# A change to a kernel

A Trainium2 kernel in Tile. Each change is traced through the code before it is run; then its result is given, and at the end why.

## The inputs

From the reference program:

~~~python
D_MODEL = 1024
BATCH = 1
SEQ = 256
DEPTH = 2
N_A = DEPTH // 2
N_B = DEPTH - N_A
N_DENSE = (DEPTH + 1) // 2
N_MOE = DEPTH // 2
GLA_HEADS = 4
GLA_DK = D_MODEL // 2 // GLA_HEADS
GLA_DV = D_MODEL // GLA_HEADS
GLA_QK = GLA_HEADS * GLA_DK
GLA_V = GLA_HEADS * GLA_DV
GLA_GATE_RANK = 16
GLA_GATE_NORM = 16.0
GLA_CHUNK = 64
GLA_IN = 2 * GLA_QK + GLA_V + GLA_GATE_RANK + GLA_V
SB_HEADS = 8
SB_HEAD_DIM = D_MODEL // SB_HEADS
SB_BLOCK = 128
FFN_DIM = 2816
N_EXPERTS = 8
TOP_K = 2
EXPERT_DIM = 3584
RMS_EPS = 1e-6
CTX_LEN = 256
GRID_W = 64
N_EVEN = (DEPTH + 1) // 2
N_ODD = DEPTH // 2
A_GROUPS = 4
A_GROUP_DIM = 128
A_WIDTH = A_GROUPS * A_GROUP_DIM
A_CHUNK = 128
B_HEADS = 4
B_HEAD_DIM = 128
B_WIDTH = B_HEADS * B_HEAD_DIM
B_CONV = 3
GDN_CHUNK = 64
AB_SPLITS = (A_WIDTH, 2 * A_WIDTH, 2 * A_WIDTH + 3 * B_WIDTH, 2 * A_WIDTH + 4 * B_WIDTH,
             2 * A_WIDTH + 4 * B_WIDTH + 2 * B_HEADS)
AB_IN = 2 * A_WIDTH + 4 * B_WIDTH + 4 * B_HEADS
C_HEADS = 8
def setup_inputs(seed=0):
    out = dict(first_inputs(seed))
    for name, value in second_inputs(seed + 1).items():
        if name != "x":
            out[name + "_2"] = value
    return out
def setup_inputs(seed=0):
    import zlib
    import numpy as np
    out = dict(_drawn_inputs(seed))
    spreads = {}
    factors = {'ada_b_2': 2.747,
     'norm1_g_2': 4.412,
     'norm2_g_2': 3.21,
     'a_ln_g_2': 8.0,
     'a_ln_b_2': 24.552,
     'b_norm_g_2': 8.0,
     'mla_q_norm_g_2': 8.0,
     'mla_kv_norm_g_2': 8.0,
     'final_g_2': 8.034}
    for name, (base, spread) in spreads.items():
        noise = np.random.default_rng([zlib.crc32(name.encode()), seed]).standard_normal(out[name].shape)
        drawn = base * np.exp(spread * noise) if base else spread * noise
        out[name] = __import__('jax').numpy.asarray(drawn.astype(out[name].dtype))
    for name, factor in factors.items():
        out[name] = (out[name] * factor).astype(out[name].dtype)
    return out
~~~

## The kernel

This version passes the check below. Parts that the changes do not touch are left out, as marked.

~~~python
from contextlib import ExitStack
import numpy as np
import concourse.bass as bass
import concourse.tile as tile
from concourse import mybir
F32 = mybir.dt.float32
F32R = mybir.dt.float32r
BF16 = mybir.dt.bfloat16
I32 = mybir.dt.int32
U32 = mybir.dt.uint32
AF = mybir.ActivationFunctionType
ALU = mybir.AluOpType
AX = mybir.AxisListType
PSUM = bass.MemoryType.PSUM
DRAM = bass.MemoryType.DRAM
P = 128
D = 1024
KD = D // P
T = 256
EPS = 1e-6
FFN = 2816
FT = FFN // P
EDIM = 3584
# ... lines 24 to 30 stand in the diff
    same = (r // 64) == (c // 64)
    f = np.float32
    out = {}
    out["ident"] = np.eye(P, dtype=f)
    out["up_incl"] = ((r <= c) & same).astype(f)
    out["lo_incl"] = ((r >= c) & same).astype(f)
    out["up_strict"] = ((r < c) & same).astype(f)
    out["lo_strict"] = ((r > c) & same).astype(f)
    out["neg_lo"] = -(r > c).astype(f)
    out["strict_up"] = (r < c).astype(f)
    out["iota"] = np.broadcast_to(np.arange(P, dtype=f)[None, :], (P, P))
    off, parts, o = {}, [], 0
    for k, v in out.items():
        off[k] = (o, v.shape[1])
        o += v.shape[1]
        parts.append(v)
    return np.ascontiguousarray(np.concatenate(parts, axis=1)).astype(f), off
CONSTS, COFF = _consts()
def _late():
    f = np.float32
    r = np.arange(P)[:, None]
    c = np.arange(P)[None, :]
    same = (r // 64) == (c // 64)
    out = np.zeros((3, P, 512), f)
    out[0, :, :P] = ((r <= c) & same) / 16.0
    out[0, :, P:T] = ((r > c) & same) / 16.0
    rot = np.zeros((P, P), f)
# ... lines 58 to 62 left out
    row = np.repeat(np.arange(T // 64, dtype=f), 64)
# ... lines 64 to 75 left out
def pack_params(inp):
    parts, off, o = [], {}, 0
    def add(name, v):
        nonlocal o
        off[name] = (o, v.shape[1])
# ... lines 81 to 87 left out
    return np.ascontiguousarray(np.concatenate(parts, axis=1)), off
def pack_wide(inp):
    ln_g = np.broadcast_to(inp["a_ln_g_2"].reshape(1, 512), (P, 512))
    ln_b = np.broadcast_to(inp["a_ln_b_2"].reshape(1, 512), (P, 512))
    bs = np.broadcast_to(inp["a_bs_2"].reshape(1, 512), (P, 512))
    ws = inp["a_ws_2"][0].transpose(2, 0, 1).reshape(P, 512)
    return np.ascontiguousarray(np.concatenate([ln_g, ln_b, bs, ws], axis=1))
def pack_gate(inp):
    return np.ascontiguousarray(np.concatenate([inp["gla_w_gate_up"][0], inp["gla_b_gate"]], axis=0))
def fm(x):
    return np.ascontiguousarray(x.reshape(x.shape[0], -1, P).transpose(2, 1, 0))
WEIGHT_NAMES = (
    "gla_w_in", "gla_w_out", "sb_w_kv", "sb_w_q", "sb_w_out", "ffn_w_gate", "ffn_w_up", "ffn_w_down", "moe_w_gate",
    "moe_w_up", "moe_w_down", "ada_w_2", "ab_w_in_2", "ab_w_out_2", "mla_w_in_2", "mla_w_uq_2", "mla_w_ukv_2",
    "mla_w_out_2", "ffn_w_up_2", "ffn_w_down_2",
)
PAR_COLS = sum(n for _, n in COLS) + KD * NE + 16
class Weights:
    def __init__(self):
        self.at, self.items, self.size = {}, [], 0
    def chunk(self, name, lead, k0, kc, cols):
        key = (name, lead, k0, kc, tuple(cols))
        if key not in self.at:
            n = kc * sum(b - a for a, b in cols)
            self.at[key] = (self.size, n)
            self.items.append(key)
            self.size += P * n
        return self.at[key]
    def pack(self, inp):
        out = np.empty(self.size, np.float32)
# ... lines 118 to 123 stand in the diff
            c = 0
            for a, b in cols:
# ... lines 126 to 131 stand in the diff
        self.u = [K.unit(dt, name) for _ in range((nk * w + 511) // 512)]
# ... lines 133 to 173 stand in the diff
        self.wp = ctx.enter_context(tc.tile_pool(name="wp", bufs=2))
        self.tp = ctx.enter_context(tc.tile_pool(name="tp", bufs=6))
        self.up = ctx.enter_context(tc.tile_pool(name="up", bufs=units))
        self.dp = ctx.enter_context(tc.tile_pool(name="dp", bufs=1, space=DRAM))
# ... lines 178 to 184 stand in the diff
        cst = self.cp.tile([P, CONSTS.shape[1]], F32, name="cst")
        par = self.cp.tile([P, PAR_COLS], F32, name="par")
        self.cst, self.par = cst, par
        self.c = {k: cst[:, o:o + w] for k, (o, w) in COFF.items()}
        self.pc, o = {}, 0
        for name, n in COLS + [("wr", KD * NE), ("dtb", 8), ("alog", 8)]:
            self.pc[name] = par[:, o:o + n]
            o += n
        self.ident = self.c["ident"]
        self.ones = self.cp.tile([P, P], F32, name="ones")
        nc.vector.memset(self.ones, 1.0)
    def consts(self):
        nc, a = self.nc, self.a
        nc.sync.dma_start(self.par, a["par"])
        self.wr = self.pc["wr"]
        w = self.wr.rearrange("p (k e) -> p k e", k=KD)
        nc.vector.tensor_mul(w, w, self.pc["ffn_norm"][:, 8:16, None].to_broadcast([P, KD, NE]))
    def nm(self, s):
        self.n += 1
        return f"{s}_{self.n}"
    def unit(self, dt=F32, name="u"):
        return self.up.tile([P, 512], dt, name=self.nm(name), tag="u")
    def tmp(self, w=512, dt=F32, tag="t", bufs=None):
        return self.tp.tile([P, w], dt, name=self.nm(tag), tag=tag, bufs=bufs)
    def small(self, w):
        return self.tp.tile([P, 16], F32, name=self.nm("sm"), tag="sm", bufs=16)[:, :w]
    def psm(self):
        return self.pm.tile([P, 512], F32, name=self.nm("mm"), tag="mm")
    def psx(self):
        return self.px.tile([P, 512], F32, name=self.nm("ax"), tag="ax")
    def mm(self, out, lhsT, rhs, start=True, stop=True):
        self.nc.tensor.matmul(out, lhsT, rhs, start=start, stop=stop)
    def mm3(self, out, lh, ll, rh, rl, start, stop):
# ... lines 218 to 233 stand in the diff
        return [raw[:, i:min(i + step, n)] for i in range(0, n, step)]
    def weights(self, name, lead, k0, kc, cols, background=True):
        c = sum(b - a for a, b in cols)
        wh, wl = [], []
        raws = self.raw(name, lead, k0, kc, cols)
        while raws:
            part, w = [], 0
# ... lines 241 to 248 stand in the diff
                    self.pool_lo -= 1
                    self.nc.scalar.activation(h_, raw, AF.Copy)
                    self.nc.gpsimd.tensor_sub(l_, raw, h_.bitcast(F32))
                else:
                    self.split(h_, l_, raw)
            wh += [hi[:, i:i + c] for i in range(0, w, c)]
            wl += [lo[:, i:i + c] for i in range(0, w, c)]
        if background and self.bg is not None:
            self.bg_step()
        return wh, wl
    def bg_step(self):
        self.bg_credit += self.bg_rate
        while self.bg is not None and self.bg_credit >= 1.0:
            self.bg_credit -= 1.0
            if next(self.bg, None) is None:
                self.bg = None
    def bg_finish(self):
        if self.bg is not None:
            for _ in self.bg:
                pass
            self.bg = None
    def split(self, hi, lo, src):
        self.nc.scalar.activation(hi, src, AF.Copy)
        self.nc.vector.tensor_sub(lo, src, hi.bitcast(F32))
    def lin_w(self, w, K, c0, ncol, rhs, N, evict, cw=256, m0=0, k_off=0, parts=1):
        kc = max(1, min(K, CH // cw))
        for c in range(0, ncol, cw):
            cc = min(cw, ncol - c)
            ms = [(m, min(P, cc - m)) for m in range(0, cc, P)]
            pss = [self.psm() for _ in ms]
            for k0 in range(0, K, kc):
                kn = min(kc, K - k0)
                wh, wl = self.weights(*w, k_off + k0, kn, [(c0 + c, c0 + c + cc)])
# ... lines 282 to 291 left out
    def lin_x(self, w, K, c0, ncol, lhs, tiles, evict):
        for c in range(0, ncol, 512):
            pss = [self.psm() for _ in range(tiles)]
            for k0 in range(0, K, 4):
                kn = min(4, K - k0)
                wh, wl = self.weights(*w, k0, kn, [(c0 + c, c0 + c + 512)])
                for t in range(tiles):
                    for k in range(kn):
                        lh, ll = lhs(k0 + k, t)
                        self.mm(pss[t], lh, wh[k], start=k0 + k == 0, stop=False)
                        self.mm(pss[t], ll, wh[k], start=False, stop=False)
                        self.mm(pss[t], lh, wl[k], start=False, stop=k0 + k == K - 1)
            for t in range(tiles):
                evict(t, c, pss[t])
    def sums(self, groups, w):
        n = len(groups)
        ps = self.psx()
        for g, xs in enumerate(groups):
            for i, x in enumerate(xs):
                sq = self.tmp()[:, :w]
# ... lines 312 to 317 left out
    def square(self, x):
        nc = self.nc
        sq = [self.tmp() for _ in x.u]
# ... lines 321 to 330 left out
    def stream_sums(self, squares):
        n = len(squares)
        with self.tc.high_priority(offset=self.hp):
            ps = self.psx()
            for s, square in enumerate(squares):
                sq = square()
# ... lines 337 to 342 left out
        with self.tc.high_priority(offset=self.hp):
            return self.rsqrt(self.stream_sums([lambda x=x: self.square(x) for x in xs]), D, EPS)
    def stream_rows(self, rs, s=0):
        with self.tc.high_priority(offset=self.hp):
# ... lines 347 to 357 left out
        for _ in range(3):
# ... lines 359 to 367 left out
    def row(self, out, col, mat):
        self.mm(out, col.to_broadcast([P, P]), mat)
    def rows(self, rs, n, w, g):
        ps = self.psx()
# ... lines 372 to 380 left out
    def norm_block(self, k, x, rs, w, g, sh, hi, lo, full, eng=None):
# ... lines 382 to 402 left out
    def norm1(self, x, gain):
        dst = (FMT(self, KD, T, F32R, "h"), FMT(self, KD, T, F32R, "l"))
# ... lines 405 to 414 left out
    def token_scale(self, x):
# ... lines 416 to 418 left out
        cols = self.rstd[:, 2 * self.nts - 2:2 * self.nts]
        rows = self.unit(name="rows")[:, :T]
        ps = self.stream_rows(rs)
# ... lines 422 to 424 left out
    def norm_mod(self, streams, l, i):
        N = T * len(streams)
# ... lines 427 to 436 left out
    def block2_context(self, stage, ks=()):
        nc = self.nc
        if stage == 0:
            self.cx = self.load("cx")
            return
        if stage == 1:
            self.csq = sq = [self.unit(name="sq") for _ in self.cx.u]
            for i, (q, u) in enumerate(zip(sq, self.cx.u)):
                nc.scalar.activation(q, u, AF.Square)
                if i > 0:
                    nc.gpsimd.tensor_add(sq[0], sq[0], q)
            nc.gpsimd.tensor_add(sq[0][:, :T], sq[0][:, :T], sq[0][:, T:])
        if stage == 2:
            self.h = FMT(self, KD, 2 * T, F32R, "h"), FMT(self, KD, 2 * T, F32R, "l")
            self.crows = self.unit(name="rows")[:, :T]
            ps = self.psx()
            for t in range(2):
                self.mm(ps[:, t:t + 1], self.csq[0][:, t * P:(t + 1) * P], self.ones[:, 0:1], start=t == 0, stop=t == 1)
            self.csq = None
            nc.scalar.activation(self.crows, self.rows(self.rsqrt(ps[:, :2], D, EPS), 1, T, 0), AF.Copy)
        if stage == 3:
            for k in ks:
                t = self.unit(name="ct")[:, :T]
                self.norm_block(k, self.cx(k), self.crows, T, lambda k: self.gain[0][:, 1, 0, k:k + 1],
                                lambda k: self.m(0, 1, 0)[:, k:k + 1], lambda k: self.h[0](k, 0, T),
                                lambda k: self.h[1](k, 0, T), lambda k: t, nc.gpsimd)
# ... lines 463 to 469 left out
        with self.tc.high_priority(offset=self.hp):
# ... lines 471 to 496 left out
    def gla(self, x):
        nc, pc = self.nc, self.pc
        W = ("gla_w_in", 0)
# ... lines 500 to 504 left out
        hh, hl = self.scaled(x, pc["attn_norm"][:, 0:8])
        scale = []
# ... lines 507 to 513 left out
        lhs = lambda k, t: (hh(k, t * P, t * P + P), hl(k, t * P, t * P + P))
        self.lin_w(W, KD, 2048, 16, rhs, T, ev_glr)
        rows, cols = scale
# ... lines 517 to 590 left out
        sq = [self.tmp() for _ in range(4)]
# ... lines 592 to 600 left out
        for h in range(4):
            row = self.rows(rs, 4, T, h)
# ... lines 603 to 610 left out
    def ffn1(self, x):
        nc, pc = self.nc, self.pc
        hh, hl = self.scaled(x, pc["ffn_norm"][:, 0:8])
        rows, cols = self.token_scale(x)
        rhs = lambda k: (hh(k), hl(k))
        fh, fl = FMT(self, FT, T, F32R, "fh"), FMT(self, FT, T, F32R, "fl")
        sg = {}
# ... lines 618 to 630 left out
    def stick(self, x):
# ... lines 632 to 635 left out
        rows, cols = self.token_scale(x)
# ... lines 637 to 647 left out
        W = T + P
# ... lines 649 to 652 left out
        for h in range(8):
# ... lines 654 to 659 left out
            nc.scalar.activation(es[h], es[h], AF.Exp, scale=-1.0)
        bias = self.small(2)
        nc.vector.tensor_scalar(bias[:, 0:1], es[7][:, 0:1], 0.0, 1.0, op0=ALU.mult, op1=ALU.add)
        for h in range(8):
            nc.scalar.activation(es[h], es[h], AF.Ln, bias=bias[:, 0:1])
        nc.vector.tensor_scalar(bias[:, 1:2], es[7][:, 0:1], 0.0, None, op0=ALU.mult)
        for h in range(8):
            s, lb = es[h], ws[h]
            nc.vector.scalar_tensor_tensor(s, lb, 0.0, s, op0=ALU.max, op1=ALU.add)
# ... lines 669 to 674 left out
            nc.vector.tensor_add(lb, ls[:, :W], lb)
            nc.scalar.activation(lb, lb, AF.Exp, bias=bias[:, 1:2])
            nc.vector.tensor_mul(diag(lb), diag(lb), mb)
        self.lin_x(KV, KD, D, D, lambda k, t: (kh(k, t * P, t * P + P), kl(k, t * P, t * P + P)), 2,
                   lambda t, c, ps: nc.vector.tensor_scalar(v[t, c // 512], ps, cols[:, t:t + 1], None, op0=ALU.mult))
        for h in range(8):
            o = self.psx()
            cs = slice((h % 4) * P, (h % 4) * P + P)
            w = ws[h]
            self.mm(o[:, :T], v[0, h // 4][:, cs], w[:, :T], start=True, stop=False)
            self.mm(o[:, P:T], v[1, h // 4][:, cs], w[:, T:W], start=False, stop=True)
            self.split(oh(h), ol(h), o[:, :T])
        self.lin_w(("sb_w_out", 0), KD, 0, D, lambda k: (oh(k), ol(k)), T, self.resid(x))
    def moe(self, x):
# ... lines 689 to 698 stand in the diff
        two = lambda w: self.small(2 * w).rearrange("p (t c) -> p t c", t=2)
        v8, fi, g, g0, g1 = (two(w) for w in (8, 8, 4, 1, 1))
        i8 = self.tp.tile([P, 16], U32, name=self.nm("i8"), tag="i8", bufs=1).rearrange("p (t c) -> p t c", t=2)
        lgT = self.psx()
        for k in range(KD):
            self.mm(lgT[:NE, :T], wr[:, k, :], x(k), start=k == 0, stop=k == KD - 1)
        sums = self.stream_sums([lambda: self.square(x)])
        with tc.high_priority(offset=self.hp):
            lg = self.tmp()[:NE, :T]
            nc.vector.tensor_copy(lg, lgT[:NE, :T])
            lt = self.psx()
            for t in range(2):
                nc.tensor.transpose(lt[:, t * NE:(t + 1) * NE], lg[:, t * P:(t + 1) * P], self.ident[:NE, :NE])
            lg = two(8)
            nc.vector.tensor_copy(lg, lt[:, :2 * NE].rearrange("p (t e) -> p t e", t=2))
        self.block2_context(0)
        for k in range(KD):
            nc.scalar.activation(xg(k), x(k), AF.Copy, scale=gain[:, k:k + 1])
        with tc.high_priority(offset=self.hp):
            rs = self.rsqrt(sums, D, EPS)
# ... lines 719 to 725 left out
        io = self.c["iota"][:, None, :NE].to_broadcast([P, 2, NE])
        oh = [two(8), two(8)]
        for i in range(2):
            nc.vector.tensor_tensor(oh[i], io, fi[:, :, i:i + 1].to_broadcast([P, 2, NE]), op=ALU.is_equal)
        nc.vector.tensor_add(M, oh[0], oh[1])
        su = self.c["strict_up"]
        ps = self.psx()
        self.mm(ps[:, 0:16], su, M.rearrange("p t e -> p (t e)"), start=True, stop=False)
        self.mm(ps[:, 8:16], self.ones, M[:, 0, :], start=False, stop=True)
        nc.vector.tensor_copy(pos, ps[:, 0:16].rearrange("p (t e) -> p t e", t=2))
        nc.vector.tensor_scalar(g[:, :, 2], g[:, :, 1], 1.0, None, op0=ALU.add)
        nc.vector.reciprocal(g[:, :, 3], g[:, :, 2])
        nc.vector.tensor_mul(g[:, :, 1], g[:, :, 1], g[:, :, 3])
        nc.vector.tensor_mul(oh[0], oh[0], g[:, :, 3:4].to_broadcast([P, 2, NE]))
        nc.vector.tensor_mul(oh[1], oh[1], g[:, :, 1:2].to_broadcast([P, 2, NE]))
        nc.vector.tensor_add(G, oh[0], oh[1])
        for t in range(2):
            for c in range(2):
                ps = self.psm()
                for k in range(4):
                    nc.tensor.transpose(ps[:, k * P:(k + 1) * P], xg(4 * c + k, t * P, t * P + P), self.ident)
                nc.scalar.activation(hth[t, c], ps, AF.Copy, scale=rs[:, t:t + 1])
                nc.vector.scalar_tensor_tensor(htl[t, c], ps, rs[:, t:t + 1], hth[t, c].bitcast(F32),
                                               op0=ALU.mult, op1=ALU.subtract)
# ... lines 750 to 870 stand in the diff
        for k in range(KD):
            nc.scalar.activation(x(k), x(k), AF.Copy, scale=gain[:, k:k + 1])
        row = self.stream_rows(rs)[:, None, :].to_broadcast([P, 2, T])
        for u in x.u:
            u = u.rearrange("p (k t) -> p k t", k=2)
            nc.vector.tensor_mul(u, u, row)
    def ada(self):
        nc, pc = self.nc, self.pc
        cT = self.cp.tile([P, KD, 32], F32, name="cT")
        nc.vector.memset(cT, 0.0)
        nc.scalar.activation(cT[:, :, 0], pc["c_2"], AF.Silu)
        nc.scalar.activation(cT[:, :, 1], pc["c_ctx_2"], AF.Silu)
        self.mod = [self.cp.tile([P, 2, 48], F32, name=f"mod{l}") for l in range(2)]
        self.gain = [self.cp.tile([P, 2, 2, 8], F32, name=f"gain{l}") for l in range(2)]
        for l in range(2):
            bias = pc["ada_b_2"][:, l * 48:(l + 1) * 48]
            for g in range(3):
                acc = self.psx()
                for k in range(KD):
                    w, = self.raw("ada_w_2", l, k, 1, [(g * 2048, (g + 1) * 2048)])
                    for c in range(4):
                        self.nc.tensor.matmul(acc[32 * c:32 * c + 32, :], cT[:, k, :], w[:, c * 512:(c + 1) * 512],
                                              start=k == 0, stop=k == KD - 1, tile_position=(0, 32 * c))
                    yield True
                sb = self.tmp()
                nc.scalar.activation(sb, acc, AF.Copy)
                ps = self.psx()
                for q in range(4):
                    nc.tensor.transpose(ps[:, q * P:(q + 1) * P], sb[:, q * P:(q + 1) * P], self.ident)
# ... lines 900 to 914 left out
        nc.scalar.activation(out, ps, AF.Copy, scale=w(1))
# ... lines 916 to 926 left out
    def conv_ffn(self, l, streams):
        nc = self.nc
        N = T * len(streams)
# ... lines 930 to 935 left out
        per = FT // nh
        for hf in range(nh):
            fh, fl = FMT(self, per, N, F32R, "fh"), FMT(self, per, N, F32R, "fl")
            sg = {}
# ... lines 940 to 951 left out
            for c in range(f0, f1, 256):
                cc = min(256, f1 - c)
                parts = len(streams) if c == 0 else 1
# ... lines 955 to 971 left out
    def ab_mixer(self, cx, lat):
# ... lines 973 to 977 left out
        W, WO = ("ab_w_in_2", 0), ("ab_w_out_2", 0)
        ab = self.unit(name="ab")[:16]
        self.lin_w(W, KD, 3072, 16, rhs, N, lambda m, ps: nc.vector.tensor_copy(ab, ps), parts=2)
        G = self.gdn_gates(ab)
# ... lines 982 to 988 left out
        for hp in range(2):
            for i in range(3):
                self.lin_w(W, KD, 1024 + 512 * i + 256 * hp, 256, rhs, N, ev_qkv, m0=4 * i + 2 * hp,
                           parts=2 - hp)
        for hp in range(2):
# ... lines 994 to 1004 left out
        sg = [self.unit(name="sg") for _ in range(4)]
        self.lin_w(W, KD, 2560, 512, rhs, N, lambda m, ps: nc.scalar.activation(sg[m], ps, AF.Silu))
        hold = [self.wp.tile([P, CH], F32R, name=self.nm("ya"), tag="raw", bufs=RAWB) for _ in range(2)]
        ya = lambda k: tuple(t[:, k * N:(k + 1) * N] for t in hold)
# ... lines 1009 to 1011 left out
        yb = []
        out = lambda K, src, k_off: self.lin_w(WO, K, 0, D, src, N, self.gate_resid(streams, 0, 2), k_off=k_off)
        for hp in range(2):
# ... lines 1015 to 1022 left out
    def out2(self, w, rhs, k0, streams, l, j):
        wh, wl = self.weights(*w, k0, 2, [(0, D)])
# ... lines 1025 to 1036 left out
    def a_mixer(self, h):
        nc = self.nc
        W, N = ("ab_w_in_2", 0), 2 * T
# ... lines 1040 to 1043 left out
        def ev_v(t, c, ps):
            y = vn[t] = self.unit(name="vn")
            nc.scalar.activation(y, ps, AF.Gelu)
            st, mv = self.small(6), self.small(2)
# ... lines 1048 to 1066 left out
    def gdn_gates(self, ab):
        nc, pc = self.nc, self.pc
        cp = self.cp
        ps = self.psx()
# ... lines 1071 to 1079 left out
        nc.scalar.activation(e, e, AF.Exp, scale=-1.0)
# ... lines 1081 to 1092 left out
        ps = self.psx()
# ... lines 1094 to 1111 left out
        ps = self.psx()
# ... lines 1113 to 1117 left out
    def gdn_start(self, G):
        cut = lambda u: u.rearrange("p (q c) -> p q c", q=16)
# ... lines 1120 to 1122 left out
        out["ge"] = self.cp.tile([P, 8, 8], F32, name="ge")
# ... lines 1124 to 1133 left out
        tiles = [slice(t * P, (t + 1) * P) for t in range(4)]
        ss, pk = self.small(8), []
        for g, (_, kT, _) in enumerate(qkv):
# ... lines 1137 to 1150 left out
        for g, (_, _, vT) in enumerate(qkv):
# ... lines 1152 to 1157 left out
    def gdn_a(self, h, qkv, G, out):
# ... lines 1159 to 1163 left out
        tiles = [slice(t * P, (t + 1) * P) for t in range(4)]
# ... lines 1165 to 1181 left out
            nc.vector.tensor_copy(out["ge"][:, dh, :], eg.rearrange("p (c i) -> p c i", i=64)[:, :, 0 if d else 63])
# ... lines 1183 to 1185 left out
        ps = self.psx()
        for cs in tiles:
            nc.tensor.transpose(ps[:, cs], kt[:, cs], self.ident)
        kn = self.unit(name="kn")
        nc.scalar.activation(kn, ps, AF.Copy)
        kk, kq = self.psx(), self.psx()
        for cs in tiles:
            self.mm(kk[:, cs], kn[:, cs], kn[:, cs])
        for cs in tiles:
            self.mm(kq[:, cs], kn[:, cs], qT[:, cs])
        hs = slice(h * 4, h * 4 + 4)
# ... lines 1197 to 1206 left out
        for d, E in enumerate(Es):
            at = self.unit(name="at")
            nc.vector.tensor_mul(at, kq, E)
            out[d, h] += (at,)
    def gdn_solve(self, G, out):
# ... lines 1212 to 1214 left out
        D, A, V = hold[:, :1024], hold[:, 1024:], hold[:, :1024]
        q = lambda x: x.rearrange("p (q c) -> p c q", c=32)
        n = lambda x: x.rearrange("p (r c) -> p r c", c=32)
        lo = D[:, :512].rearrange("p (q c) -> p q c", c=32)
# ... lines 1219 to 1221 left out
        A = n(A)
# ... lines 1223 to 1225 left out
        V = n(V)
# ... lines 1227 to 1245 left out
    def gdn_b(self, hp, ch, pre, sg):
# ... lines 1247 to 1251 left out
        yb = []
# ... lines 1253 to 1273 left out
                    s2 = self.tp.tile([P, P], F32, name=self.nm("GS"), tag="GS", bufs=8)
# ... lines 1275 to 1277 left out
                        nc.vector.scalar_tensor_tensor(s2, S[c], pre["ge"][:, d * 4 + h, n:n + 1], ps[:, :P],
                                                       op0=ALU.mult, op1=ALU.add)
# ... lines 1280 to 1288 left out
        for g, o in enumerate(os):
            h = 2 * hp + g
            row = self.rows(rs, 2, 512, g)
# ... lines 1292 to 1300 left out
    def gdn_wy(self, h, G, pre):
        nc = self.nc
        four = lambda ps: ps.rearrange("p (t c) -> p t c", t=4)
        tiles = [slice(t * P, (t + 1) * P) for t in range(4)]
# ... lines 1305 to 1307 left out
        hs = slice(h * 4, h * 4 + 4)
# ... lines 1309 to 1353 left out
        ps = self.psx()
# ... lines 1355 to 1371 left out
        with self.tc.high_priority(offset=self.hp):
# ... lines 1373 to 1380 left out
    def mla(self, cx, lat):
        nc, pc = self.nc, self.pc
        N = 2 * T
# ... lines 1384 to 1387 left out
        W = ("mla_w_in_2", 0)
# ... lines 1389 to 1393 left out
        self.rot, self.cs = self.unit(name="rot"), self.unit(name="cs")
# ... lines 1395 to 1397 left out
        wh, wl = self.weights(*W, 0, KD, [(640, 704), (640, 704)])
        ps = self.psm()
# ... lines 1400 to 1404 left out
        kd, ks = self.unit(F32R, "kd"), self.unit(F32R, "ks")
# ... lines 1406 to 1410 left out
        with self.tc.high_priority(offset=self.hp):
# ... lines 1412 to 1414 left out
        with self.tc.high_priority(offset=self.hp):
            nc.vector.tensor_scalar(rq, rq, float(192 ** -0.5), None, op0=ALU.mult)
        kn = [(self.unit(F32R, "kh"), self.unit(F32R, "kl")) for _ in range(8)]
        v = {}
        for hg in range(2):
            b = [hg * D + 256 * i for i in range(4)]
            wh, wl = self.weights("mla_w_ukv_2", 0, 0, 2, [(i, i + P) for i in b] + [(i + P, i + 256) for i in b])
# ... lines 1422 to 1442 left out
        def project(hp):
            b = hp * 384
            wh, wl = self.weights("mla_w_uq_2", 0, 0, 3, [(b, b + 128), (b + 192, b + 320), (b + 128, b + 192),
# ... lines 1446 to 1465 left out
        def attend(hp):
            for hd in (2 * hp, 2 * hp + 1):
                pT = FMT(self, 4, T, F32R, "ph"), FMT(self, 4, T, F32R, "pl")
                half = slice(64 * (hd % 2), 64 * (hd % 2) + 64)
                for qt in range(2):
# ... lines 1471 to 1485 left out
                    for i in range(2):
                        hi, lo = (f.u[i].rearrange("p (t q) -> p t q", t=2)[:, :, r[0]:r[1]] for f in pT)
# ... lines 1488 to 1496 left out
        for hp in range(1, 4):
# ... lines 1498 to 1519 left out
        cx = self.cx
# ... lines 1521 to 1535 left out
    inp = {k: np.ascontiguousarray(v) for k, v in inputs.items()}
# ... lines 1537 to 1543 left out
    a["wts"] = nc.dram_tensor("in_wts", (total,), F32, kind="ExternalInput").ap()
    a["out"] = nc.dram_tensor("out_x", (P, KD, T), F32, kind="ExternalOutput").ap()
    wts = Weights()
# ... lines 1547 to 1554 left out
~~~

## The check

Each version is built for the chip and then run in the instruction-level simulator with its race detector on. The run must end, and the outputs must be finite and agree with the reference within bounds. A version can fail by a data race, a semaphore race, a deadlock, NaN or inf, wrong values, a read of memory that it has not written, or a refusal by the build. The simulator fills memory that was never written with NaN and refuses most reads of bytes that still belong to an earlier tile. Tile gives a tile its slot at its first write; tiles of one tag take their slots in the order in which the code first writes them, while other ready work may be reordered; a deadlock over slots is found when the kernel is built. The race detector takes semaphore waits and drains, with what follows from them, as order. Queue order serves between TensorE's matmuls and transposes, except in the row-tile case below; on another engine it does not order a compute instruction's write after an earlier compute instruction's read, whatever the distance. It also counts as data races, when nothing orders them, two engines on one PSUM bank and 32-partition quadrant, reads included; two matmuls from different row tiles of one tiling mode into one bank and quadrant; and two Pool instructions in which different Q7 cores both read or both write the same 16 partitions, the cores being counted from each operand's start partition. A wait on an engine's compute instruction covers its earlier compute instructions. Most reads of SBUF or PSUM bytes last written under another tensor's name are refused, padding included.

## Change 1, to the kernel above

~~~diff
--- before.py
+++ after.py
@@ -24,7 +24,10 @@
 NE = 8
 CH = 2048
 SUB = 1024
-RAWB, HIB = 4, 4
+RAWB, HLB = 4, 4
+GS = 32
+CAPS = (96, 64, 96, 64, 96, 64, 96, 64)
+RANKS = (0, 7, 1, 6, 2, 5, 3, 4)
 def _consts():
     r = np.arange(P)[:, None]
     c = np.arange(P)[None, :]
@@ -118,6 +121,9 @@
         for key in self.items:
             name, lead, k0, kc, cols = key
             o, n = self.at[key]
+            if name == "experts":
+                out[o:o + P * n] = self.expert(inp, lead).ravel()
+                continue
             w = inp[name][lead]
             w = w.reshape(-1, P, w.shape[-1])[k0:k0 + kc]
             dst = out[o:o + P * n].reshape(P, kc, -1)
@@ -126,6 +132,26 @@
                 dst[:, :, c:c + b - a] = w[:, :, a:b].transpose(1, 0, 2)
                 c += b - a
         return out
+    def experts(self):
+        at = [self.chunk("experts", e, 0, 1, [(0, 3 * D * EDIM // P)])[0] for e in range(NE)]
+        return at[0], at[1] - at[0]
+    def expert(self, inp, e):
+        gate, up = (inp[n][0, e].reshape(KD, P, EDIM) for n in ("moe_w_gate", "moe_w_up"))
+        parts = []
+        for a, w, kc in steps():
+            for k0 in range(0, KD, kc):
+                parts.append(np.stack([m[k0:k0 + kc, :, o:o + w] for m in (gate, up) for o in (a, a + w)], axis=1)
+                             .transpose(2, 0, 1, 3).reshape(P, CH))
+        down = inp["moe_w_down"][0, e].reshape(-1, 2, P, D)
+        parts += [m.transpose(1, 0, 2).reshape(P, CH) for m in down]
+        return np.stack(parts)
+def steps():
+    out, a = [], 0
+    while a < EDIM:
+        w = min(512, (EDIM - a) // 2)
+        out.append((a, w, CH // (4 * w)))
+        a += 2 * w
+    return out
 class FMT:
     def __init__(self, K, nk, w, dt=F32, name="f"):
         self.w, self.nk = w, nk
@@ -133,41 +159,37 @@
     def __call__(self, k, a=0, b=None):
         u, o = divmod(k * self.w, 512)
         return self.u[u][:, o + a:o + (self.w if b is None else b)]
-def moe_order():
-    gate_up = lambda e, c: [(w, (0, e), k, 4, [(c * 512, c * 512 + 512)]) for w in ("moe_w_gate", "moe_w_up") for k in (0, 4)]
-    down = lambda e, c: [("moe_w_down", (0, e), k, 2, [(0, D)]) for k in (4 * c, 4 * c + 2)]
-    C, out = EDIM // 512, []
-    for e in range(NE):
-        last = e == NE - 1
-        for c in range(C):
-            out += gate_up(e, c)
-            if last and c > 0:
-                out += down(e, c - 1)
-        for c in range(C - 1 if last else 0, C):
-            out += down(e, c)
-    return out
 class Ahead:
-    def __init__(self, K):
-        self.K, self.order, self.loaded, self.used = K, moe_order(), [], 0
-    def in_units(self, i):
-        return (i - 3) % 8 < 4 if i < 126 else i < 250 and i % 7 < 3
-    def depth(self, i):
-        return 8 if i < 126 else 7 if i < 250 else 4
+    def __init__(self, K, off, homes=10, depth=10):
+        self.K, self.off, self.loaded, self.used = K, off, [], 0
+        self.homes, self.depth = homes, depth
+        self.n = K.wts.experts()[1] // (P * CH)
     def fill(self, n):
-        while len(self.loaded) < min(n, len(self.order)):
-            self.loaded.append(self.K.raw(*self.order[len(self.loaded)], units=self.in_units(len(self.loaded))))
-        return [r for q in self.loaded if q for r in q]
-    def next(self, key):
+        K = self.K
+        while len(self.loaded) < min(n, NE * self.n):
+            i = len(self.loaded)
+            p, c = divmod(i, self.n)
+            o = self.off[p] + c * P * CH
+            src = K.a["wts"][bass.ds(o, P * CH)].rearrange("(p n) -> p n", p=P)
+            home = (i + self.homes - 8) % self.homes
+            if home > 1:
+                t = K.wp.tile([P, CH], F32, name=K.nm("raw"), tag="raw" if home % 2 else "hl", bufs=RAWB if home % 2 else HLB)
+                K.nc.sync.dma_start(t, src)
+                blocks = [t[:, j * 512:(j + 1) * 512] for j in range(CH // 512)]
+            else:
+                blocks = [K.unit(name="raw") for _ in range(CH // 512)]
+                for j, u in enumerate(blocks):
+                    K.nc.sync.dma_start(u, src[:, j * 512:(j + 1) * 512])
+            self.loaded.append(blocks)
+        return [b for q in self.loaded if q for b in q]
+    def next(self):
         i = self.used
-        assert self.order[i] == key
         self.used += 1
-        self.K.ahead = None
-        self.fill(i + self.depth(i))
-        self.K.ahead = self
+        self.fill(i + self.depth)
         out, self.loaded[i] = self.loaded[i], None
         return out
 class Kern:
-    def __init__(self, ctx, tc, wts, a, units=53):
+    def __init__(self, ctx, tc, wts, a, units=45):
         self.ctx, self.tc, self.nc, self.a, self.wts = ctx, tc, tc.nc, a, wts
         nc = self.nc
         self.cp = ctx.enter_context(tc.tile_pool(name="cp", bufs=1))
@@ -178,7 +200,6 @@
         self.pm = ctx.enter_context(tc.tile_pool(name="pm", bufs=4, space=PSUM))
         self.px = ctx.enter_context(tc.tile_pool(name="px", bufs=4, space=PSUM))
         self.n = self.nts = self.pool_lo = 0
-        self.ahead = None
         self.rstd = self.cp.tile([P, 8], F32, name="rstd")
         self.hp = 150
         self.bg = None
@@ -218,16 +239,9 @@
         self.mm(out, lh, rh, start=start, stop=False)
         self.mm(out, lh, rl, start=False, stop=False)
         self.mm(out, ll, rh, start=False, stop=stop)
-    def raw(self, name, lead, k0, kc, cols, units=False):
-        if self.ahead is not None:
-            return self.ahead.next((name, lead, k0, kc, cols))
+    def raw(self, name, lead, k0, kc, cols):
         o, n = self.wts.chunk(name, lead, k0, kc, cols)
         src = self.a["wts"][o:o + P * n].rearrange("(p n) -> p n", p=P)
-        if units:
-            raw = [self.unit(name="raw") for _ in range(n // 512)]
-            for i, u in enumerate(raw):
-                self.nc.sync.dma_start(u, src[:, i * 512:(i + 1) * 512])
-            return raw
         raw = self.wp.tile([P, CH], F32, name=self.nm("raw"), tag="raw", bufs=RAWB)
         self.nc.sync.dma_start(raw[:, :n], src)
         step = n // kc * max(1, SUB * kc // n)
@@ -241,8 +255,8 @@
             while raws and w + raws[0].shape[1] <= SUB:
                 part.append((raws[0], w))
                 w += raws.pop(0).shape[1]
-            hi = self.wp.tile([P, SUB], F32R, name=self.nm("whi"), tag="whi", bufs=HIB)[:, :w]
-            lo = self.wp.tile([P, SUB], F32R, name=self.nm("wlo"), tag="wlo", bufs=HIB)[:, :w]
+            hl = self.wp.tile([P, 2 * SUB], F32R, name=self.nm("whl"), tag="hl", bufs=HLB)
+            hi, lo = hl[:, :w], hl[:, SUB:SUB + w]
             for raw, o in part:
                 h_, l_ = (t[:, o:o + raw.shape[1]] for t in (hi, lo))
                 if self.pool_lo:
@@ -689,10 +703,11 @@
         nc, pc, tc = self.nc, self.pc, self.tc
         hth = {(t, c): self.unit(F32R, "hth") for t in range(2) for c in range(2)}
         htl = {(t, c): self.unit(F32R, "htl") for t in range(2) for c in range(2)}
-        rt = self.cp.tile([P, 3, 2, NE], F32, name="route")
-        M, G, pos = rt[:, 0], rt[:, 1], rt[:, 2]
-        cnt = self.small(2)
-        cnti = self.cp.tile([P, 1], I32, name="cnti")
+        rt = self.cp.tile([P, NE, NE], F32, name="route")
+        M, G, pos, cnt, begin = rt[:, 0:2], rt[:, 2:4], rt[:, 4:6], rt[:, 6], rt[:, 7]
+        io8 = self.c["iota"][:, :NE]
+        first, stride = self.wts.experts()
+        nc.vector.tensor_scalar(begin, io8, float(stride), None, op0=ALU.mult)
         xg = FMT(self, KD, T)
         wr = self.wr.rearrange("p (k e) -> p k e", k=KD)
         gain = pc["ffn_norm"][:, 8:16]
@@ -750,121 +765,177 @@
         ps = self.psx()
         for t in range(2):
             self.mm(ps[:, :NE], self.ones, M[:, t, :], start=t == 0, stop=t == 1)
-        nc.vector.tensor_reduce(cnt[:, 0:1], ps[:, :NE], axis=AX.X, op=ALU.max)
-        nc.vector.tensor_copy(cnti, cnt[:, 0:1])
+        nc.vector.tensor_copy(cnt, ps[:, :NE])
+        srt, place = self.sort(rt, io8, cnt)
         self.mark("experts")
-        ahead = Ahead(self)
-        held = ahead.fill(7)
-        n = nc.values_load(cnti[0:1, 0:1], min_val=0, max_val=2 * P,
-                           skip_runtime_bounds_check_because="a count of 256 tokens is at most 256")
-        with tc.If(n > P):
-            self.experts(P, x, hth, htl, M, G, pos)
-            for u in [rt[:, 0, 0]] + self.cx.u + held:
+        ahead = Ahead(self, [first] * NE)
+        held = ahead.fill(8)
+        n = nc.values_load(place[0:1, NE:NE + 1], min_val=-2 * P, max_val=2 * P,
+                           skip_runtime_bounds_check_because="a count of 256 tokens less a capacity")
+        begins = [first] + [first + nc.values_load(place[0:1, r:r + 1], engines=[mybir.EngineType.SP], min_val=0,
+                                                   max_val=(NE - 1) * stride,
+                                                   skip_runtime_bounds_check_because="one of eight experts' begins")
+                            for r in RANKS[1:]]
+        ahead.off = begins
+        with tc.If(n > 0):
+            self.experts(x, hth, htl, srt, Ahead(self, begins, 2, 3), 0)
+            self.experts(x, hth, htl, srt, Ahead(self, begins, 2, 3), 1)
+            for u in [rt[:, 0]] + self.cx.u + held:
                 nc.vector.tensor_copy(u[:, :1], u[:, :1])
-        self.ahead = ahead
-        self.experts(0, x, hth, htl, M, G, pos)
-        self.ahead = None
-    def experts(self, base, x, hth, htl, M, G, pos):
+        self.experts(x, hth, htl, srt, ahead)
+    def sort(self, rt, io8, cnt):
+        nc = self.nc
+        sq = lambda t: t[:, :NE * NE].rearrange("p (a b) -> p a b", a=NE)
+        key, rank, worst = self.small(NE), self.small(NE), self.small(NE)
+        nc.vector.scalar_tensor_tensor(key, cnt, float(NE), io8, op0=ALU.mult, op1=ALU.subtract)
+        nc.vector.tensor_scalar(key[:, 0:1], key[:, 0:1], 8192.0, None, op0=ALU.add)
+        gt, R = sq(self.tmp()), sq(self.tmp())
+        nc.vector.tensor_tensor(gt, key[:, None, :].to_broadcast([P, NE, NE]),
+                                key[:, :, None].to_broadcast([P, NE, NE]), op=ALU.is_gt)
+        nc.vector.tensor_reduce(rank, gt, axis=AX.X, op=ALU.add)
+        nc.vector.tensor_tensor(R, io8[:, :, None].to_broadcast([P, NE, NE]),
+                                rank[:, None, :].to_broadcast([P, NE, NE]), op=ALU.is_equal)
+        pick = self.tmp().rearrange("p (a r e) -> p a r e", a=NE, r=NE)
+        nc.vector.tensor_mul(pick, rt[:, :, None, :].to_broadcast([P, NE, NE, NE]),
+                             R[:, None, :, :].to_broadcast([P, NE, NE, NE]))
+        srt = self.cp.tile([P, NE, NE], F32, name="sorted")
+        nc.vector.tensor_reduce(srt, pick, axis=AX.X, op=ALU.add)
+        place = self.cp.tile([P, NE + 1], I32, name="place")
+        nc.vector.tensor_copy(place[:, :NE], srt[:, 7])
+        cap = self.small(NE)
+        for r in range(NE):
+            if r == 0 or CAPS[RANKS.index(r)] != CAPS[RANKS.index(r - 1)]:
+                nc.vector.memset(cap[:, r:], float(CAPS[RANKS.index(r)]))
+        nc.vector.tensor_sub(worst, srt[:, 6], cap)
+        nc.vector.tensor_reduce(key[:, 0:1], worst, axis=AX.X, op=ALU.max)
+        nc.vector.tensor_copy(place[:, NE:], key[:, 0:1])
+        return srt, place
+    def experts(self, x, hth, htl, srt, ahead, over=None):
+        caps = CAPS if over is None else (CAPS[0],) * NE
+        base = [0 if over is None else CAPS[p] + over * CAPS[0] for p in range(NE)]
+        todo = {(6, 0): (1,), (6, 1): (2,)}
+        for k in range(0, KD, 2):
+            todo[divmod(27 + k // 2, 4)] = (3, [k, k + 1])
+        sets = ([0], [1, 2, 3], [4, 5], [6, 7]) if over is None else [[p, p + 1] for p in range(0, NE, 2)]
+        nxt = None
+        for i, places in enumerate(sets):
+            if nxt is None:
+                with self.tc.high_priority(offset=self.hp if over is None else 0):
+                    nxt = self.gather(places, caps, base, hth, htl, srt)
+            cur, nxt = nxt, None
+            for p in places:
+                last = p == places[-1] and i + 1 < len(sets)
+                for s in self.expert(x, *cur[p], ahead):
+                    if over is None and (p, s) in todo:
+                        self.block2_context(*todo[p, s])
+                    if s == 3 and last:
+                        nxt = self.gather(sets[i + 1], caps, base, hth, htl, srt)
+    def expert(self, x, slots, xg, pT, ahead):
+        nc = self.nc
+        groups = slots // GS
+        ge = lambda g: slice(g * GS, g * GS + GS)
+        hT = []
+        for s, (a, w, kc) in enumerate(steps()):
+            pss = [self.psm() if g < 2 else self.psx() for g in range(groups)]
+            for k0 in range(0, KD, kc):
+                blocks = ahead.next()
+                for k in range(k0, k0 + kc):
+                    for g in range(groups):
+                        for q in range(4):
+                            o = ((k - k0) * 4 + q) * w
+                            self.nc.tensor.matmul(pss[g][q * GS:(q + 1) * GS, :w], xg[:, k, ge(g)],
+                                                  blocks[o // 512][:, o % 512:o % 512 + w], start=k == 0,
+                                                  stop=k == KD - 1, tile_position=(0, q * GS))
+            nb, hs = w // P, [None] * groups
+            for g in range(groups):
+                sg, ht = self.tmp()[64:, :w], self.tmp()[64:, :w]
+                nc.scalar.activation(sg, pss[g][:64, :w], AF.Silu)
+                nc.vector.tensor_mul(ht, pss[g][64:, :w], sg)
+                if g % 2 == 0:
+                    pt, u = self.psx(), self.unit(name="hT")
+                    n = min(groups - g, 2) * nb * 64
+                at = (g % 2) * nb * 64
+                for b in range(nb):
+                    nc.tensor.transpose(pt[:, at + b * 64:at + b * 64 + 64], ht[:, b * P:(b + 1) * P],
+                                        self.ident[64:, 64:])
+                if g % 2 or g == groups - 1:
+                    if g < 2:
+                        nc.scalar.activation(u[:, :n], pt[:, :n], AF.Copy)
+                    else:
+                        nc.vector.tensor_copy(u[:, :n], pt[:, :n])
+                hs[g] = u[:, at:at + nb * 64]
+            for c in range(2):
+                for b in range(nb):
+                    hT.append([h[:, b * 64 + c * GS:b * 64 + c * GS + GS] for h in hs])
+            yield s
+        ya, yb = self.psm(), self.psx() if groups > 2 else None
+        y = [(ya, ya, yb)[g][:, (g % 2) * 256:(g % 2) * 256 + 256] for g in range(groups)]
+        for k0 in range(0, EDIM // P, 2):
+            blocks = ahead.next()
+            for k in range(k0, k0 + 2):
+                for g in range(groups):
+                    for q in range(4):
+                        o = (k - k0) * D + q * 256
+                        self.nc.tensor.matmul(y[g][q * GS:(q + 1) * GS], hT[k][g],
+                                              blocks[o // 512][:, o % 512:o % 512 + 256], start=k == 0 and g != 1,
+                                              stop=k == EDIM // P - 1 and (g != 0), tile_position=(0, q * GS))
+        Y = [self.unit(name="Y") for _ in range(2)]
+        for g in range(groups):
+            for q in range(4):
+                dst, src = Y[q // 2][ge(g), (q % 2) * 256:(q % 2) * 256 + 256], y[g][q * GS:(q + 1) * GS]
+                if q % 2:
+                    nc.scalar.activation(dst, src, AF.Copy)
+                else:
+                    nc.vector.tensor_copy(dst, src)
+        for i, u in enumerate(x.u):
+            ps = self.psx()
+            for q in range(2):
+                m = 2 * i + q
+                self.mm(ps[:, q * T:(q + 1) * T], Y[m // 4][:slots, (m % 4) * P:(m % 4 + 1) * P], pT[:slots])
+            nc.vector.tensor_add(u, ps, u)
+        yield len(steps())
+    def gather(self, places, caps, base, hth, htl, srt):
         nc = self.nc
         io = self.c["iota"]
-        if base:
-            io = self.tmp()[:, :P]
-            nc.vector.tensor_scalar(io, self.c["iota"], float(base), None, op0=ALU.add)
-        steps = {(6, 0): (1,), (6, 2): (2,)}
-        for k in range(KD):
-            steps[divmod(45 + k, 7)] = (3, [k])
-        if base == 0:
-            with self.tc.high_priority(offset=self.hp):
-                nxt = self.gather(0, io, hth, htl, M, G, pos)
-        for e in range(NE):
-            j = e % 2
-            if j == 0:
-                if base:
-                    nxt = self.gather(e, io, hth, htl, M, G, pos)
-                xh, xl, pT, gs = nxt
-            lhs = lambda k, t: (xh(k, j * P, j * P + P), xl(k, j * P, j * P + P))
-            y, hs, chunks = [None, None], {}, EDIM // 512
-            inter = base != 0 or e == NE - 1
-            def down(c):
-                if c == 0:
-                    y[:] = self.psm(), self.psm()
-                for k0 in (4 * c, 4 * c + 2):
-                    wh, wl = self.weights("moe_w_down", (0, e), k0, 2, [(0, D)])
-                    for kk in range(2):
-                        k = k0 + kk
-                        lh, ll = (h_[:, (k % 4) * P:(k % 4 + 1) * P] for h_ in hs[c])
-                        st, sp = k == 0, k == EDIM // P - 1
-                        for hf in range(2):
-                            cs = slice(hf * 512, hf * 512 + 512)
-                            self.mm(y[hf], lh, wh[kk][:, cs], start=st, stop=False)
-                            self.mm(y[hf], ll, wh[kk][:, cs], start=False, stop=False)
-                            self.mm(y[hf], lh, wl[kk][:, cs], start=False, stop=sp)
-                hs.pop(c)
-            for c in range(chunks):
-                sg, ht = self.tmp(), self.tmp()
-                self.lin_x(("moe_w_gate", (0, e)), KD, c * 512, 512, lhs, 1,
-                           lambda t, cc, ps: nc.scalar.activation(sg, ps, AF.Silu))
-                self.lin_x(("moe_w_up", (0, e)), KD, c * 512, 512, lhs, 1,
-                           lambda t, cc, ps: nc.vector.tensor_mul(ht, ps, sg))
-                ps = self.psx()
-                for k in range(4):
-                    nc.tensor.transpose(ps[:, k * P:(k + 1) * P], ht[:, k * P:(k + 1) * P], self.ident)
-                hs[c] = self.unit(F32R, "eh"), self.unit(F32R, "el")
-                self.split(*hs[c], ps)
-                if inter and c > 0:
-                    down(c - 1)
-                if base == 0 and (e, c) in steps:
-                    self.block2_context(*steps[e, c])
-            if base == 0 and j == 1 and e + 1 < NE:
-                nxt = self.gather(e + 1, io, hth, htl, M, G, pos)
-            for c in range(chunks - 1 if inter else 0, chunks):
-                down(c)
-            yh = [self.unit(F32R, "yh") for _ in range(2)]
-            yl = [self.unit(F32R, "yl") for _ in range(2)]
-            for hf in range(2):
-                nc.scalar.activation(yh[hf], y[hf], AF.Copy, scale=gs[:, j:j + 1])
-                nc.vector.scalar_tensor_tensor(yl[hf], y[hf], gs[:, j:j + 1], yh[hf].bitcast(F32),
-                                               op0=ALU.mult, op1=ALU.subtract)
-            for i, u in enumerate(x.u):
-                ps = self.psx()
-                for q in range(2):
-                    m = 2 * i + q
-                    ms = slice((m % 4) * P, (m % 4) * P + P)
-                    o = ps[:, q * T:(q + 1) * T]
-                    self.mm(o, yh[m // 4][:, ms], pT[:, j * T:(j + 1) * T], start=True, stop=False)
-                    self.mm(o, yl[m // 4][:, ms], pT[:, j * T:(j + 1) * T], start=False, stop=True)
-                nc.vector.tensor_add(u, ps, u)
-    def gather(self, e, io, hth, htl, M, G, pos):
-        nc = self.nc
-        xh, xl = FMT(self, KD, T, F32R, "xh"), FMT(self, KD, T, F32R, "xl")
-        pr = self.unit(F32R, "pr").rearrange("p (t s) -> p t s", t=2)
-        for t in range(2):
-            for q in range(2):
-                nc.vector.tensor_scalar(pr[:, t, q * P:(q + 1) * P], io, pos[:, t, e + q:e + q + 1],
-                                        M[:, t, e + q:e + q + 1], op0=ALU.is_equal, op1=ALU.mult)
-        for k in range(KD):
+        n = sum(caps[p] for p in places)
+        at = {p: sum(caps[q] for q in places if q < p) for p in places}
+        pr = self.unit(F32R, "pr")[:, :2 * n].rearrange("p (t s) -> p t s", t=2)
+        pg = self.unit(name="pg")[:, :2 * n].rearrange("p (t s) -> p t s", t=2)
+        for p in places:
+            r, c = RANKS[p], caps[p]
+            pos = srt[:, 4:6, r:r + 1]
+            if base[p]:
+                pos = self.small(2)[:, :, None]
+                nc.vector.tensor_scalar(pos, srt[:, 4:6, r:r + 1], -float(base[p]), None, op0=ALU.add)
+            for dst, row in ((pr, 0), (pg, 2)):
+                for t in range(2):
+                    nc.vector.tensor_scalar(dst[:, t, at[p]:at[p] + c], io[:, :c], pos[:, t], srt[:, row + t, r:r + 1],
+                                            op0=ALU.is_equal, op1=ALU.mult)
+        xg = self.wp.tile([P, KD * 224], F32, name=self.nm("xg"), tag="xg", bufs=2)[:, :KD * n]
+        xg = xg.rearrange("p (k s) -> p k s", k=KD)
+        per = 512 // n
+        for k0 in range(0, KD, per):
+            kn = min(per, KD - k0)
             ps = self.psx()
-            ks = slice((k % 4) * P, (k % 4) * P + P)
-            for i, src in enumerate((hth, htl)):
-                for t in range(2):
-                    self.mm(ps[:, i * T:(i + 1) * T], src[t, k // 4][:, ks], pr[:, t, :], start=t == 0, stop=t == 1)
-            nc.scalar.activation(xh(k), ps[:, :T], AF.Copy)
-            nc.vector.tensor_copy(xl(k), ps[:, T:])
-        pT = self.unit(F32R, "pT")
-        gs = self.small(2)
-        psg = self.psx()
-        for q in range(2):
+            for k in range(k0, k0 + kn):
+                ks = slice((k % 4) * P, (k % 4) * P + P)
+                for i, src in enumerate((hth, htl)):
+                    for t in range(2):
+                        self.mm(ps[:, (k - k0) * n:(k - k0 + 1) * n], src[t, k // 4][:, ks], pr[:, t, :],
+                                start=i == 0 and t == 0, stop=i == 1 and t == 1)
+            nc.scalar.activation(xg[:, k0:k0 + kn], ps[:, :kn * n].rearrange("p (k s) -> p k s", k=kn), AF.Copy)
+        out = {}
+        for i, p in enumerate(places):
+            c = caps[p]
+            if i % 2 == 0:
+                ps, pT = self.psx(), self.unit(name="pT")
+                two = places[i:i + 2]
             for t in range(2):
-                self.mm(psg[:, q:q + 1], pr[:, t, q * P:(q + 1) * P].bitcast(F32), G[:, t, e + q:e + q + 1],
-                        start=t == 0, stop=t == 1)
-        nc.vector.tensor_copy(gs, psg[:, 0:2])
-        ps = self.psx()
-        for q in range(2):
-            for t in range(2):
-                nc.tensor.transpose(ps[:, (2 * q + t) * P:(2 * q + t + 1) * P],
-                                    pr[:, t, q * P:(q + 1) * P].bitcast(F32), self.ident)
-        nc.scalar.activation(pT, ps, AF.Copy)
-        return xh, xl, pT, gs
+                nc.tensor.transpose(ps[:c, (i % 2) * T + t * P:(i % 2) * T + (t + 1) * P], pg[:, t, at[p]:at[p] + c], self.ident)
+            o = slice((i % 2) * T, (i % 2) * T + T)
+            nc.vector.tensor_copy(pT[:c, o], ps[:c, o])
+            out[p] = (c, xg[:, :, at[p]:at[p] + c], pT[:, o])
+        return out
     def rms_out(self, x, gain):
         nc = self.nc
         rs = self.stream_rstd([x])
~~~

### Trace

1. Hunks in order.
- Constants: `HIB` becomes `HLB`; `GS`, `CAPS`, `RANKS` are new.
- `Weights`: key `"experts"`, `expert()` and `steps()` set the DRAM layout.
- `Ahead`: tags `raw`, `hl`, `u`; chunk counter; DRAM offsets per place.
- `Kern`: `units` 53 to 45; `raw` loses its unit path.
- `weights`: tags `whi`/`wlo` become one `hl` tile.
- `moe`: `rt` is [128,8,8]; `begin` is added; the count test becomes an excess test; seven SP register loads.
- `sort`, `experts`, `expert`, `gather`: rewritten, with 32-column tiles in PSUM, tag `xg`, and `hT`, `Y`, `pT`, `pg` units.

2. DRAM layout. `steps()` gives (0,512,1), (1024,512,1), (2048,512,1), (3072,256,2): 8+8+8+4 = 28 chunks, plus 14 for down, so 42. `3*D*EDIM//P` = 86016 = 42·2048, so `self.n` is 42. The stack (kc,4,P,w) transposed by (2,0,1,3) puts (k,q) at `((k-k0)*4+q)*w`, the offset `expert` reads. With w=256, k-k0=1, q=3, o=1792: block 3, columns 256:512. Down chunks are (P,2,D), read at `(k-k0)*D+q*256`. Host and kernel agree.

3. Are begins exact in fp32? The stride is 128·86016 = 21·2^19; seven times that is 147·2^19, beyond 2^24 but only 8 significant bits wide. `pick` has one nonzero term per sum, so `srt[:,7]` and its int32 copy are exact. Place 0 uses static `first`, so expert 0 must have rank 0: its key gets 8192 added, against a maximum of 2047 elsewhere.

4. Sort. `gt[a,b] = key[b] > key[a]`, keys `8*cnt - e` are distinct, and rank counts the larger ones. `R[r,e]` and `pick[a,r,e]` give `srt[a,r]`. Is every row of `rt` written before `pick` reads it? `begin` at the top, M and G from `oh`, `pos` by its copy, `cnt` from PSUM: all eight. `pick` fills 512 elements of a 512-column tmp.

5. Capacities. Ranks 0..3 have 96 and 4..7 have 64; the `cap` memsets happen at r=0 and r=4, which matches. Excess passes cover 64+96+96 = 256 and 96+192 = 288, enough for 256 tokens. `worst` is at most 192 and at least -96, inside the declared range.

6. Prefetch. Home is (i+2)%10: chunks 0..7 alternate `hl`, `raw`, four each; 8 and 9 go to 8 units. `next(1)` fills chunk 10 in `hl`, the slot of chunk 0, whose matmuls are already emitted. `next(9)` fills chunk 18 in units, where chunk 8 was consumed. The last trip stops at 336. Inside the If, homes=2 gives only units, so the eight held chunks block nothing; `held` is touched at its end.

7. Gather. n is 96, 224, 160, 160 (192 in excess passes). 2n is at most 448 of 512; `xg` holds 8·224; `per` is 5, 2, 3, 3, 2, so the PSUM width is at most 480. Each k opens with start at i=0, t=0 and closes before the next k, so the later clear hits bits of finished columns only.

8. Gate and up accumulation. M=32, outputs at partitions 0,32,64,96 with `tile_position=(0,q*GS)`. Each quadrant has its own start at k=0, w≤512 is one bank, and both operands are F32. PSUM rules: a clear covers the bank times the written quadrants, so q=1 does not disturb q=0.

9. Do groups 0 and 1, sharing `ya`, clear each other? At k=0 all four q of g=0 start and clear each quadrant. Then g=1 has `g != 1` false, finds clear bits at columns 256:512 and overwrites. The Trainium skill's PSUM page gives this idiom for disjoint columns. Matmuls complete in program order. `yb` starts itself.

10. SiLU writes sg at partitions 64..127 from PSUM 0..63; ht reads PSUM and sg, both at 64. The transpose uses `ht` at 64 with `ident[64:,64:]`, so the identity matches. Columns 0:32 are half c=0 and 32:64 are c=1; hT index a/128 + c·nb + b equals k. For 3 groups, n=512 then 256; everything read was written.

11. Row tiles: transposes from rows 64..127 and the final K=64 matmuls at rows 0..63 both rotate through `ax` banks. Could they meet without order? Each reuse waits for the ACT or DVE reader of the old tile, which waited for the old writes. That closes it.

12. Y eviction: DVE reads quadrants 0 and 2, ACT reads 1 and 3 of `ya`. The quadrants are disjoint, so no collision. The final product reads `Y[:slots]` and `pT[:slots]`, both fully written.

13. Space. `wp` was 32+16+16 KiB; now 32+32 KiB plus 2·7168 = 14336 bytes. Units return 16384 bytes. The total falls by about 1.7 KiB after the small tiles.

14. Units in the excess pass: hth/htl 8, x 4, cx 4, hT 8, raw 12, pr/pg 2, pT 2, Y 2 = 42 even if all peaked together. In the main pass at (7,2): x 4, cx 4, h 16, rows 1, raw 8, hT 4, pT 1, Y 2, ct 2 = 42. Both fit 45.

15. Later phases with 45 units. `conv_ffn` on two streams holds x and cx 8 and, presumably, h 16. With nh=2, fh and fl add 11+11, giving 46, which would deadlock. The line setting `nh` and the call are left out, as are most of `mla` and `ab_mixer`. This is the open risk, but unproven.

16. PSUM slots: with 3 groups `ax` serves pss[2], pt, pt, then yb, each read soon afterwards; `mm` serves two plus ya. Four each suffice. `gather` runs at s==3, after pss is read.

17. Weighing: no printed line yields a fault. The riskiest new access is g=1's accumulation in `ya`, closed by `start=k == 0 and g != 1` after g=0's start. The unit reduction in unseen phases is the chief doubt, a deadlock if real. The forecast is a pass.

Verdict before the run: it passes the check (chance of passing: 64 in 100).

### Result

The version deadlocked.

~~~text
DeadlockException: Deadlock detected!
Tile fl_6230_35914 (needed by I-36793, InstTensorTensor from kernel.py::286) is waiting for a slot of tag 'u' of pool 'up' (bufs=45); all of that tag's slots are held by fh_6209_35893, fh_6210_35894, fh_6211_35895, fh_6212_35896, fh_6213_35897, fh_6214_35898, fh_6215_35899, fh_6216_35900, fh_6217_35901, fh_6218_35902, fh_6219_35903, fl_6220_35904, fl_6221_35905, fl_6222_35906, fl_6223_35907, fl_6224_35908, fl_6225_35909, fl_6226_35910, fl_6227_35911, fl_6228_35912, fl_6229_35913, h_6159_35743, h_6160_35744, h_6161_35745, h_6162_35746, h_6163_35747, h_6164_35748, h_6165_35749, h_6166_35750, l_6 [cut]
Tile whl_6340_37024 (needed by I-37025, InstActivation from kernel.py::285) is waiting for a slot of tag 'hl' of pool 'wp' (bufs=4); all of that tag's slots are held by whl_6326_36854, whl_6333_36939, whl_6337_36968, whl_6338_36971.
Tile mm_6334_36964 (needed by I-36974, InstMatmult from kernel.py::237) is waiting for a slot of tag 'mm' of pool 'pm' (bufs=4); all of that tag's slots are held by mm_6320_36794, mm_6321_36795, mm_6327_36879, mm_6328_36880.
Tile raw_6381_37228 (needed by I-37229, InstDMACopy from kernel.py::246) is waiting for a slot of tag 'raw' of pool 'wp' (bufs=4); all of that tag's slots are held by raw_6339_37022, raw_6343_37051, raw_6346_37107, raw_6372_37158.
If the tiles on a line above must be live at the same time, raise bufs= for their tag or give some of them another tag.
  line 1618, in kernel: with tile.TileContext(nc) as tc:
~~~

## Trying a fix

Step 15 found it: `fl_6230` is the 46th unit. The message shows 11 `fh`, 10 `fl` and 8 `h` tiles, then is cut; eight `l` and eight stream units likely complete the 45. `units=45` is at fault; single-buffering `xg` pays for `units + 4`.

~~~diff
--- before.py
+++ after.py
@@ -196,5 +196,5 @@
         self.wp = ctx.enter_context(tc.tile_pool(name="wp", bufs=2))
         self.tp = ctx.enter_context(tc.tile_pool(name="tp", bufs=6))
-        self.up = ctx.enter_context(tc.tile_pool(name="up", bufs=units))
+        self.up = ctx.enter_context(tc.tile_pool(name="up", bufs=units + 4))
         self.dp = ctx.enter_context(tc.tile_pool(name="dp", bufs=1, space=DRAM))
         self.pm = ctx.enter_context(tc.tile_pool(name="pm", bufs=4, space=PSUM))
@@ -912,5 +912,5 @@
                     nc.vector.tensor_scalar(dst[:, t, at[p]:at[p] + c], io[:, :c], pos[:, t], srt[:, row + t, r:r + 1],
                                             op0=ALU.is_equal, op1=ALU.mult)
-        xg = self.wp.tile([P, KD * 224], F32, name=self.nm("xg"), tag="xg", bufs=2)[:, :KD * n]
+        xg = self.wp.tile([P, KD * 224], F32, name=self.nm("xg"), tag="xg", bufs=1)[:, :KD * n]
         xg = xg.rearrange("p (k s) -> p k s", k=KD)
         per = 512 // n
~~~

The 46th unit gets a slot, with three spare. Four units add 8192 bytes and one `xg` buffer returns 7168, so the total stays below the passing kernel's. A later `gather` runs after `s == 3`, the old `xg`'s last read, so one slot cannot deadlock. The remaining risk is a left-out phase after `conv_ffn`, likely `mla`, that needs more than 49 of the former 53 units, or a data race that the build failure hid. Chance of passing: 64 in 100.

The patched version passed the check.

The run confirms that 49 units and one `xg` buffer let every phase be ordered; it was in the simulator, not on a chip. Neither hunk was tested alone, nor is it shown that 46 units are too few. The `l` and stream counts were inferred. The patch cures the fault and gives up the second `xg` buffer, so no eviction of the next `gather` can overlap the last gate and up reads. The default `units=45` could be raised by four instead of writing `units + 4`, with `xg` still at one buffer.

## Why change 1 failed

Tiles of one tag that must live at the same time need a slot each, since a slot is freed only after its tile's last access. The last advice line of the deadlock message rests on this rule. Before the change, the default `units=53` gave the two-stream `conv_ffn` room for its residual streams, its `h` and `l` pair and one part's `fh` and `fl` together. With 45, the last `fl` tile found every slot held.

On a chip. The build stops while the instructions are being ordered, so no program exists and nothing reaches a chip.

The trace in hindsight. Step 15 reached the right sum, "giving 46, which would deadlock", but called it "unproven", and step 17 then forecast a pass. The value of `nh` was taken to be open, although the printed code narrows it. `per = FT // nh` with FT=22 leaves 1, 2, 11 or 22 if the split is even. An `nh` of 1 needs 44 units for `fh` and `fl`, and 68 in all, which the earlier 53 excludes. If `f0` and `f1` bound one such part, `cc = min(256, f1 - c)` shortens a piece only when `per` is odd. That suggests an `nh` of 2 or 22, though it proves neither, since such a guard may never act. Of the two, 2 needs more units and was the value to count with. A two-stream `h` pair of 16 units is printed in `block2_context`, stage 2. That the pair in `conv_ffn` has the same size is an inference, since the lines that make it are left out.

Steps 13 and 14 were sound on space and on the expert phase, but they gave no evidence for the later phases that share the lowered pool. Step 13's 14336 bytes for `xg` also showed where room could be found: the patched version takes back half of them.

To carry over. When a change lowers the `bufs` of a pool that the whole kernel shares, count the tiles live together in every phase that uses it, including untouched ones. Use the old limit and the loop bounds to narrow shapes that are not printed.
